# A change to a kernel

A Trainium2 kernel in raw Bass. Each change is traced through the code before it is run; then its result is given, and at the end why.

## The inputs

From the reference program:

~~~python
D_MODEL = 1024
BATCH = 1
SEQ = 256
DEPTH = 1
CHUNK = 64
N_META = 16
Q_BLOCK = 128
N_PAD = Q_BLOCK - N_META
PREFIX = N_PAD + N_META
MIX_WIDTH = D_MODEL
RET_HEADS = 4
RET_DV = (MIX_WIDTH // 2) // RET_HEADS
RET_DK = RET_DV // 2
FOX_HEADS = 8
FOX_DH = (MIX_WIDTH // 2) // FOX_HEADS
D_FF = 2816
CONV_W = 3
ROPE_BASE = 10000.0
EPS = 1e-6
NEG = -1e30
RET_QK = RET_HEADS * RET_DK
RET_V = RET_HEADS * RET_DV
FOX_W = FOX_HEADS * FOX_DH
SPLIT_POINTS = (RET_QK, 2 * RET_QK, 2 * RET_QK + RET_V, 2 * RET_QK + 2 * RET_V,
                2 * RET_QK + 2 * RET_V + FOX_W, 2 * RET_QK + 2 * RET_V + 2 * FOX_W,
                2 * RET_QK + 2 * RET_V + 3 * FOX_W)
IN_WIDTH = 2 * RET_QK + 2 * RET_V + 3 * FOX_W + FOX_HEADS
DEPTH_2 = 2
SB_HEADS = 8
SB_HEAD_DIM = 64
SB_WIDTH = SB_HEADS * SB_HEAD_DIM
CONV_CH = D_MODEL // 2
CONV_K = 31
NORM_EPS = 1e-6
LN_EPS = 1e-5
IN_SIZES = [SB_WIDTH, SB_WIDTH, SB_WIDTH, CONV_CH, CONV_CH, D_MODEL, D_MODEL]
def setup_inputs(seed=0):
    out = dict(first_inputs(seed))
    for name, value in second_inputs(seed + 1).items():
        if name != "x":
            out[name + "_2"] = value
    return out
def setup_inputs(seed=0):
    import zlib
    import numpy as np
    out = dict(_drawn_inputs(seed))
    spreads = {}
    factors = {'ret_norm_g': 5.411,
     'ffn_norm_g': 3.419,
     'conv_b': 5.02,
     'conv_b_2': 3.576,
     'conv_ln_b_2': 6.626}
    for name, (base, spread) in spreads.items():
        noise = np.random.default_rng([zlib.crc32(name.encode()), seed]).standard_normal(out[name].shape)
        drawn = base * np.exp(spread * noise) if base else spread * noise
        out[name] = __import__('jax').numpy.asarray(drawn.astype(out[name].dtype))
    for name, factor in factors.items():
        out[name] = (out[name] * factor).astype(out[name].dtype)
    return out
~~~

## The kernel

This version passes the check below. Parts that the changes do not touch are left out, as marked.

~~~python
from contextlib import ExitStack
import numpy as np
import concourse.bass as bass
from concourse import mybir
F32 = mybir.dt.float32
F32R = mybir.dt.float32r
ALU = mybir.AluOpType
ACT = mybir.ActivationFunctionType
P = 128
D = 1024
DC = D // P
SEQ, META = 256, 16
T = META + SEQ
FF = 2816
FC = FF // P
# ... lines 16 to 18 left out
SB_H, SB_DH = 8, 64
CONV_W, CONV_K = 3, 31
CC = 4
PAD = 112
EPS, LN_EPS, NEG = 1e-6, 1e-5, -1e30
# ... lines 24 to 26 left out
BLK = [(0, 128), (128, 256), (256, 272)]
SB_AT = [0, 272, 416]
SBW = 432
FOX_AT = [0, 128, 384]
FOXW = 656
RET_FROM = [0, 80, 208]
# ... lines 33 to 36 left out
L_UPA, L_DNA, L_MIX, L_AC, L_WO, L_UPB, L_DNB = 0, 11, 15, 24, 26, 28, 39
PER_LAYER = 43
N_UP, N_DN, N_WO, N_QKV1, N_MIX, N_AC = 11, 4, 2, 6, 9, 2
# ... lines 40 to 55 left out
for name, n in [("later", T), ("mask", FOXW), ("dist", RETW), ("cos", T), ("sin", T), ("prob", FOXW),
                ("probT", SBW), ("fvT", 3 * 512), ("decay", 2 * T), ("wff", 64), ("fbias", 8), ("ff", 24),
                ("lf", 24), ("fe", 24), ("rtok", 4), ("mx", 4), ("nmx", 4), ("rsum", 4), ("rinv", 4)]:
# ... lines 59 to 63 left out
SC2 = {}
for name, n in [("kpad", CC * 384), ("u", CC * (CONV_K - 1 + T)), ("y", CC * T), ("soft", SBW),
                ("keep", SBW), ("attn", SBW)]:
    SC2[name] = (o, n)
    o += n
SC2_N = o
o = SC2["y"][0]
for name, n in [("gate", 2 * (T + 2)), ("act", 2 * T), ("up", T), ("prod", 2 * T)]:
# ... lines 72 to 77 stand in the diff
def build(nc, hT, meta2, w8, w11, wff, fbias, prm_d, cst1_d, cst_d, outT):
    ctx = ExitStack()
    with ctx:
        def sb(name, shape, dt=F32):
            return ctx.enter_context(nc.sbuf_tensor(name, shape, dt))
        def sem(name):
            return ctx.enter_context(nc.semaphore(name))
        raw = sb("raw", [P, 4, S11])
        whi = sb("whi", [P, 4, S11], F32R)
        wlo = sb("wlo", [P, 4, S11], F32R)
        h = sb("h", [P, DC, T])
        xh = sb("xh", [P, DC, T], F32R)
        xl = sb("xl", [P, DC, T], F32R)
        ah = sb("ah", [P, FC, T], F32R)
        al = sb("al", [P, FC, T], F32R)
        proj = sb("proj", [P, 24, T])
        vT = sb("vT", [P, 3, 512])
# ... lines 95 to 98 left out
        acc = sb("acc", [P, T])
        sq = sb("sq", [P, 2, T])
        rinv = sb("rinv", [P, T])
# ... lines 102 to 105 left out
        unseen = cst[:, 3 * P:3 * P + SBW]
# ... lines 107 to 118 left out
        kpad = s2("kpad").rearrange("p (c n) -> p c n", c=CC)
        u = s2("u").rearrange("p (c n) -> p c n", c=CC)
        y = s2("y").rearrange("p (c n) -> p c n", c=CC)
        soft, keep, attn = s2("soft"), s2("keep"), s2("attn")
# ... lines 123 to 126 left out
        W = [ctx.enter_context(nc.psum_tensor(f"W{i}", [P, 512], F32)) for i in range(4)]
        X = [ctx.enter_context(nc.psum_tensor(f"X{i}", [P, 512], F32)) for i in range(4)]
# ... lines 129 to 131 left out
        mm_done = sem("mm_done")
        evac_done = sem("evac_done")
        xh_ready, xl_ready = sem("xh_ready"), sem("xl_ready")
# ... lines 135 to 155 left out
        glu_sig, u_ready, conv_step = (sem(x) for x in ("glu_sig", "u_ready", "conv_step"))
        v2_mm, v2_ready = sem("v2_mm"), sem("v2_ready")
        z_mm, soft_step, sp_step, keep_ready, cum_mm, arg_ready, attn_ready, o_mm, o_hi, o_lo = (
            sem(x) for x in ("z_mm", "soft_step", "sp_step", "keep_ready", "cum_mm", "arg_ready",
                             "attn_ready", "o_mm", "o_hi", "o_lo"))
        ln_step, ln_sum, ln_mm, ln_cent, ln_sq, ln_var, ln_sqrt, ln_rcp, ln_norm, ln_silu, s_hi, s_lo = (
            sem(x) for x in ("ln_step", "ln_sum", "ln_mm", "ln_cent", "ln_sq", "ln_var", "ln_sqrt", "ln_rcp", "ln_norm",
                             "ln_silu", "s_hi", "s_lo"))
        sig_ready, mix_ready, mix_hi, mix_lo = (
            sem(x) for x in ("sig_ready", "mix_ready", "mix_hi", "mix_lo"))
        out_ready, out_sent = sem("out_ready"), sem("out_sent")
        block = ctx.enter_context(nc.Block())
        POOL_ALL, SHARED = (0, 1, 2, 3), (0, 2)
        def ahead(j, own, nxt):
            return (0, 3, *own) if j == 0 else (1, j - 1, *nxt)
        K8A, K8S, K11 = (S8, POOL_ALL), (S8, SHARED), (S11, SHARED)
        @block.sync
        def _(sp):
# ... lines 174 to 210 left out
            sp.wait_ge(out_ready, DC)
# ... lines 212 to 214 left out
        def _(pool):
            def lo(g, j, cols):
                pool.wait_ge(hi_ready[j], g + 1)
                pool.tensor_tensor(wlo[:, j, 0:cols], raw[:, j, 0:cols], whi[:, j, 0:cols].bitcast(F32),
                                   ALU.subtract).then_inc(lo_ready[j], 1)
            def los(n, g, kind):
                cols, slots = kind
                with pool.Fori(0, n) as i:
                    for j in slots:
                        lo(g + i, j, cols)
            los(N_QKV1, G_QKV1, K8A)
            los(N_WO, G_WO1, K8S)
            los(N_UP, G_UP1, K8S)
            los(N_DN, G_DN1, K11)
            with pool.Fori(0, LAYERS) as l:
                g = G_LAYER + PER_LAYER * l
                los(N_UP, g + L_UPA, K8S)
                los(N_DN, g + L_DNA, K11)
                los(N_MIX, g + L_MIX, K8A)
                los(N_AC, g + L_AC, K8S)
                los(N_WO, g + L_WO, K8S)
                los(N_UP, g + L_UPB, K8S)
                los(N_DN, g + L_DNB, K11)
        @block.scalar
        def _(act):
            def hi(g, j, cols, first=False):
                act.wait_ge(raw_landed[j], 16 * g + 16)
                if not first:
                    act.wait_ge(mm_done, 4 * g + j - 3)
                act.activation(whi[:, j, 0:cols], raw[:, j, 0:cols], ACT.Copy).then_inc(hi_ready[j], 1)
            def hi_ahead(g, j, own, nxt):
                dg, slot, cols, _ = ahead(j, own, nxt)
                hi(g + dg, slot, cols, first=isinstance(g, int) and g + dg == 0)
            def warm_up(func):
                act.activation(warm[:, 1:2], warm[:, 0:1], func)
            def sqrt_stat(p):
                act.wait_ge(var_ready, p + 1)
                act.activation(rinv[:, :], rinv[:, :], ACT.Sqrt).then_inc(sqrt_ready, 1)
# ... lines 253 to 255 left out
            def square(p, m, b):
                act.activation(sq[:, b, :], h[:, bass.ds(m, 1), :], ACT.Square).then_inc(sq_ready, 1)
# ... lines 258 to 306 left out
            def fox_exp(hd):
                act.wait_ge(fl_max, hd + 1)
                for b, (a, e) in enumerate(BLK):
                    r = e - a
                    w = FOX_AT[b + 1] - FOX_AT[b] if b < 2 else T
                    ins = act.activation(prob[0:r, FOX_AT[b]:FOX_AT[b] + w], prob[0:r, FOX_AT[b]:FOX_AT[b] + w],
# ... lines 313 to 352 left out
            act.wait_ge(evac_done, 4 * N_QKV1)
            act.activation(proj[:, RG:RG + 4, :], proj[:, RG:RG + 4, :], ACT.Silu).then_inc(rg_ready, 1)
            act.wait_ge(rvar_ready, RET_H)
            act.activation(proj[:, RET_VAR:RET_VAR + 4, :], proj[:, RET_VAR:RET_VAR + 4, :],
                           ACT.Sqrt).then_inc(rsqrt_ready, 1)
            for hd in range(RET_H):
                act.wait_ge(ro_ready, hd + 1)
                act.activation(ah[:, hd, :], proj[:, RET_O + hd, :], ACT.Copy).then_inc(ro_hi, 1)
            out_proj(G_WO1, 1)
            sqrt_stat(1)
            ffn_up(G_UP1, 0, K8S, K11, conv=True)
            ffn_down(G_DN1, 2, K8S)
            sqrt_stat(2)
            for m in range(DC):
                act.wait_ge(trans_done, m + 2)
                act.wait_ge(acc_done, 8 * 3 + m - 1)
# ... lines 369 to 378 stand in the diff
                    act.activation(soft, soft, ACT.Ln, bias=1.0).then_inc(soft_step, 1)
                def weights(hd):
                    act.wait_ge(arg_ready, SB_H * l + hd + 1)
                    act.activation(attn, attn, ACT.Exp).then_inc(attn_ready, 1)
# ... lines 383 to 433 stand in the diff
                out_proj(ga + N_AC, p)
            with act.Fori(0, LAYERS) as l:
                g, p = G_LAYER + PER_LAYER * l, 4 + 3 * l
                sqrt_stat(p - 1)
                ffn_up(g + L_UPA, 1 + 2 * l, K8S, K11)
                ffn_down(g + L_DNA, p, K8A)
                sqrt_stat(p)
                mixer(g + L_MIX, l, p + 1)
                sqrt_stat(p + 1)
                ffn_up(g + L_UPB, 2 + 2 * l, K8S, K11)
                ffn_down(g + L_DNB, p + 2, K8S)
            sqrt_stat(3 + 3 * LAYERS)
        @block.vector
        def _(dve):
            def lo_ahead(g, j, own, nxt):
                dg, slot, cols, pools = ahead(j, own, nxt)
                if slot not in pools:
                    dve.wait_ge(hi_ready[slot], g + dg + 1)
                    dve.tensor_tensor(wlo[:, slot, 0:cols], raw[:, slot, 0:cols], whi[:, slot, 0:cols].bitcast(F32),
                                      ALU.subtract).then_inc(lo_ready[slot], 1)
            def norm_factor(p):
                dve.wait_ge(stat_mm, p + 1)
                dve.tensor_scalar(rinv[:, :], X[3][:, 0:T], 1.0 / D, EPS, ALU.mult, ALU.add).then_inc(var_ready, 1)
                dve.wait_ge(sqrt_ready, p + 1)
                dve.reciprocal(rinv[:, :], rinv[:, :]).then_inc(r_ready, 1)
            def scaled(out, bank, n, cols=(0, T)):
                dve.wait_ge(mm_done, n)
                return dve.tensor_tensor(out, W[bank][:, cols[0]:cols[1]], rinv[:, :], ALU.mult)
            def split_tail(p, m, b):
                dve.wait_ge(xh_ready, 8 * p + m + 1)
                dve.scalar_tensor_tensor(xl[:, bass.ds(m, 1), :], h[:, bass.ds(m, 1), :],
                                         prm[:, bass.ds(PRM_G + 8 * p + m, 1)],
                                         xh[:, bass.ds(m, 1), :].bitcast(F32), ALU.mult, ALU.subtract).then_inc(xl_ready, 1)
# ... lines 467 to 472 left out
                dve.tensor_tensor(acc[:, :], acc[:, :], sq[:, b, :], ALU.add).then_inc(acc_done, 1)
            def residual(p, m, b, bank, n, slabs, coef):
                dve.wait_ge(mm_done, n)
                dve.scalar_tensor_tensor(h[:, bass.ds(m, 1), :], W[bank][:, 0:T], coef, h[:, bass.ds(m, 1), :],
                                         ALU.mult, ALU.add).then_inc(evac_done, slabs)
                dve.wait_ge(evac_done, n)
                split_tail(p, m, b)
            def clear_sum():
                dve.memset(acc[:, :], 0.0).then_inc(acc_zero, 1)
            def ffn_up(g, f, p, own, nxt, conv=False):
                def group(i, own, nxt):
# ... lines 484 to 490 stand in the diff
                            scaled(gate[:, b, 2:T + 2], j, n).then_inc(evac_done, 1)
                        elif j % 2 == 0:
                            scaled(gate[:, b, 2:T + 2], j, n).then_inc(evac_done, 1)
                            dve.wait_ge(evac_done, n)
                            w = [prm[:, bass.ds(PRM_CW1 + CONV_W * c + k, 1)] for k in range(CONV_W)]
                            dve.tensor_scalar(actv[:, b, :], gate[:, b, 0:T], w[0], prm[:, bass.ds(PRM_CB1 + c, 1)],
                                              ALU.mult, ALU.add).then_inc(cv_step, 1)
                            dve.wait_ge(cv_step, 2 * c + 1)
                            dve.scalar_tensor_tensor(actv[:, b, :], gate[:, b, 1:T + 1], w[1], actv[:, b, :],
                                                     ALU.mult, ALU.add).then_inc(cv_step, 1)
                            dve.wait_ge(cv_step, 2 * c + 2)
                            dve.scalar_tensor_tensor(gate[:, b, 2:T + 2], gate[:, b, 2:T + 2], w[2], actv[:, b, :],
                                                     ALU.mult, ALU.add).then_inc(conv_ready, 1)
                        else:
                            scaled(upv, j, n).then_inc(evac_done, 1)
# ... lines 506 to 511 stand in the diff
                            dve.tensor_tensor(al[:, bass.ds(cc, 1), :], prod[:, j - 2, :],
                                              ah[:, bass.ds(cc, 1), :].bitcast(F32), ALU.subtract).then_inc(al_ready, 1)
                with dve.Fori(0, N_UP - 1) as i:
                    group(i, own, own)
                group(N_UP - 1, own, nxt)
            def ffn_down(g, p, nxt, coef):
                def group(i, nxt):
                    for j in range(4):
                        lo_ahead(g + i, j, K11, nxt)
# ... lines 521 to 542 left out
            def rows(b):
                return BLK[b][1] - BLK[b][0]
# ... lines 545 to 670 left out
            for hd in range(RET_H):
                dve.scalar_tensor_tensor(proj[:, RET_O + hd, :], proj[:, RET_O + hd, :], prm[:, PRM_RETG + hd:PRM_RETG + hd + 1],
                                         proj[:, RET_VAR + hd, :], ALU.mult, ALU.mult).then_inc(rn_step, 1)
            for hd in range(RET_H):
                dve.wait_ge(rn_step, 2 + hd)
                dve.tensor_tensor(proj[:, RET_O + hd, :], proj[:, RET_O + hd, :], proj[:, RG + hd, :],
                                  ALU.mult).then_inc(ro_ready, 1)
            for hd in range(RET_H):
                dve.wait_ge(ro_hi, hd + 1)
                dve.tensor_tensor(al[:, hd, :], proj[:, RET_O + hd, :], ah[:, hd, :].bitcast(F32),
                                  ALU.subtract).then_inc(ro_lo, 1)
# ... lines 682 to 685 left out
            ffn_up(G_UP1, 0, 1, K8S, K11, conv=True)
            ffn_down(G_DN1, 2, K8S, 1.0)
# ... lines 688 to 692 left out
            for m in range(DC):
                dve.scalar_tensor_tensor(h[:, m, META:T], h[:, m, META:T], prm[:, PRM_G + 16 + m:PRM_G + 17 + m],
                                         rinv[:, META:T], ALU.mult, ALU.mult).then_inc(trans_done, 1)
            for m in range(DC):
                dve.wait_ge(trans_done, m + 2)
                split_tail(3, m, m % 2)
            dve.memset(kpad[:, :, T:], 0.0).then_inc(zero_set, 1)
# ... lines 700 to 815 stand in the diff
                        ins = dve.tensor_tensor(proj[:, GCV + m, :], W[m % 4][:, 0:T], proj[:, GCV + m, :], ALU.mult)
                    ins.then_inc(evac_done, 1)
                    dve.wait_ge(evac_done, 4 * gb + j + 1)
                    for m in (2 * j, 2 * j + 1):
                        dve.tensor_tensor(proj[:, GSB + m, :], proj[:, GSB + m, :], proj[:, GCV + m, :],
                                          ALU.add).then_inc(mix_ready, 1)
                    for m in (2 * j, 2 * j + 1):
                        dve.wait_ge(mix_hi, DC * l + m + 1)
                        dve.tensor_tensor(al[:, DC + m, :], proj[:, GSB + m, :], ah[:, DC + m, :].bitcast(F32),
                                          ALU.subtract).then_inc(mix_lo, 1)
                out_proj(ga + N_AC, p)
# ... lines 827 to 839 left out
            for m in range(DC):
                dve.scalar_tensor_tensor(h[:, m, META:T], h[:, m, META:T], prm[:, PRM_G + 72 + m:PRM_G + 73 + m],
                                         rinv[:, META:T], ALU.mult, ALU.mult).then_inc(out_ready, 1)
        @block.tensor
        def _(pe):
# ... lines 845 to 847 left out
            def slab(g, j, rhs, out, at=0, start=True, stop=True, each=None):
                pe.wait_ge(lo_ready[j], g + 1)
                for k, (mh, ml) in enumerate(rhs):
# ... lines 851 to 855 left out
                    ins = pe.matmul(out, wlo[:, j, w], mh, start=False, stop=stop and k == len(rhs) - 1,
                                    skip_group_check=True)
                return ins
            X_RHS = [(xh[:, k, :], xl[:, k, :]) for k in range(DC)]
            A_RHS = [(ah[:, k, :], al[:, k, :]) for k in range(FC)]
            def stat(p):
                pe.wait_ge(acc_done, 8 * p + 8)
                pe.matmul(X[3][:, 0:T], ones, acc[:, :], start=True, stop=True, skip_group_check=True).then_inc(stat_mm, 1)
            def project(g, j, rhs, each=None, behind=3):
                emptied(4 * g + j - behind)
                slab(g, j, rhs, W[j][:, 0:T], each=each).then_inc(mm_done, 1)
# ... lines 867 to 892 left out
            def turn(out, c, src, b):
                a, e = BLK[b]
                if b < 2:
                    return pe.transpose(out[:, P * c:P * c + P], src[:, a:e], ident)
                return mm(out[0:16, P * c:P * c + P], src[:, a:e], ident, c == 0)
            def forget_logits():
# ... lines 899 to 901 left out
                for b, (a, e) in enumerate(BLK):
# ... lines 903 to 907 left out
                    ins = mm(X[2][0:r, 32 + b:33 + b], acc[:, a:e], ones[:, 0:1], False)
                ins.then_inc(ff_mm, 1)
            def fox_logits(hd):
# ... lines 911 to 918 left out
                def bias(out, b, m):
                    w = BLK[b][1]
                    for jb in range(b + 1):
                        a, e = BLK[jb]
                        lf = lf_s[0:e - a, 8 * jb + hd:8 * jb + hd + 1].to_broadcast([e - a, m])
                        ins = mm(out[:, a:w], lf, later[0:e - a, 0:w - a], False)
# ... lines 925 to 941 left out
            def fox_values(hd):
# ... lines 943 to 946 left out
                for b in range(3):
                    r = BLK[b][1] - BLK[b][0]
                    ins = mm(X[3][p0:p0 + 64, BLK[b][0]:T], fvT[0:r, b, 64 * hd:64 * hd + 64],
                             probT[0:r, SB_AT[b]:SB_AT[b] + T - BLK[b][0]], b == 0)
                ins.then_inc(fo_mm, 1)
            def ret_scores(hd):
# ... lines 953 to 958 left out
                for b in range(3):
# ... lines 960 to 962 left out
                    for half in range(2):
                        ins = mm(X[min(b, 1)][0:e - a, at:at + w], proj[p0:p0 + 32, ROTK + half, a:e],
                                 proj[p0:p0 + 32, ROTQ + half, RET_FROM[b]:T], b < 2 and half == 0)
                ins.then_inc(rs_mm, 1)
            def ret_values(hd):
# ... lines 968 to 972 left out
                for b in range(3):
                    r = BLK[b][1] - BLK[b][0]
                    ins = mm(X[2][:, RET_FROM[b]:T], vT[0:r, b, P * hd:P * hd + P],
# ... lines 976 to 985 left out
            for s in range(4 * N_QKV1):
# ... lines 987 to 992 left out
                if s == 11:
                    pe.wait_ge(evac_done, 12)
                    pe.wait_ge(var_ready, 1)
                    for b, bank in enumerate((0, 1, 3)):
                        for c in range(CC):
                            ins = turn(X[bank], c, proj[:, FV + c, :], b)
# ... lines 999 to 1005 left out
                if q in (8, 9):
                    pe.wait_ge(fl_max, FOX_H)
                    pe.wait_ge(evac_done, 20)
                    if q == 9:
                        pe.wait_ge(vt_ready, 4)
                    for b, bank in ((0, 0), (1, 1)) if q == 8 else ((2, 0),):
                        for c in range(CC):
                            ins = turn(X[bank], c, proj[:, RV + c, :], b)
                        ins.then_inc(vt_mm, 1)
# ... lines 1015 to 1022 left out
            ret_sums(2)
            ret_values(3)
            ret_sums(3)
            pe.wait_ge(fo_lo, CC)
            out_proj(G_WO1, A_RHS[CC:DC] + A_RHS[0:CC], (ro_lo, 0, CC))
            ffn_up(G_UP1, 1)
            ffn_down(G_DN1, 0)
            stat(2)
# ... lines 1031 to 1041 stand in the diff
                        ins = mm(X[bank][:, SB_AT[b]:SB_AT[b] + w], kpad[p0:p0 + 64, c, a:a + P],
                                 proj[p0:p0 + 64, QQ + c, a:T], b == 0)
                    ins.then_inc(z_mm, 1)
                def sums(hd):
                    bank = hd % 2
                    pe.wait_ge(keep_ready, SB_H * l + hd + 1)
                    for b in range(3):
                        for jb in range(b, 3):
                            r = BLK[jb][1] - BLK[jb][0]
                            w = T - P * jb
                            ins = mm(X[bank][:, SB_AT[b] + P * (jb - b):SB_AT[b] + P * (jb - b) + w],
                                     (trige if jb == b else ones)[0:r, :], keep[0:r, SB_AT[jb]:SB_AT[jb] + w], False)
                    ins.then_inc(cum_mm, 1)
                def values(hd):
                    c, p0 = hd // 2, 64 * (hd % 2)
                    pe.wait_ge(attn_ready, SB_H * l + hd + 1)
                    if hd == 0:
                        pe.wait_ge(v2_ready, 3 * l + 3)
                    elif p0 == 0:
                        pe.wait_ge(o_lo, CC * l + c)
                    for b in range(3):
                        r = BLK[b][1] - BLK[b][0]
# ... lines 1064 to 1094 stand in the diff
                def branch(ga, j, rhs):
                    emptied(4 * ga + j - 1)
# ... lines 1097 to 1108 stand in the diff
                out_proj(ga + N_AC, A_RHS[DC:2 * DC], (mix_lo, DC * l, 0), behind=(1, 2, 2, 3))
            with pe.Fori(0, LAYERS) as l:
                g, p = G_LAYER + PER_LAYER * l, 4 + 3 * l
                ffn_up(g + L_UPA, p - 1)
                ffn_down(g + L_DNA, 1 + 2 * l)
                mixer(g + L_MIX, l)
                ffn_up(g + L_UPB, p + 1)
                ffn_down(g + L_DNB, 2 + 2 * l)
            stat(3 + 3 * LAYERS)
def tiles(w, cols):
    k = w.shape[0] // P
    return w[:, cols].reshape(k, P, P).transpose(1, 0, 2).reshape(P, k * P)
def chunk_cols(start, n):
    return [np.arange(start + P * c, start + P * c + P) for c in range(n)]
def interleaved(a, b):
    return [x for pair in zip(a, b) for x in pair]
# ... lines 1125 to 1129 left out
def branch_slabs(w):
    cols = chunk_cols(0, DC)
# ... lines 1132 to 1134 left out
def constants():
# ... lines 1136 to 1138 left out
    unseen = np.ones((P, SBW))
    for b, (a, e) in enumerate(BLK):
        key, query = P * b + i[:, None], np.arange(P * b, T)[None, :]
# ... lines 1142 to 1159 left out
def kernel(**inputs):
# ... lines 1161 to 1165 left out
    order = chunk_cols(at[4], 12) + half_heads(at[0]) + half_heads(at[1]) + chunk_cols(at[2], 8)
    s8 = [tiles(w_in, c) for c in order]
    w_out = np.roll(a["w_out"][0], D // 2, axis=0)
    s8 += [tiles(w_out, c) for c in chunk_cols(0, DC)]
    s8 += [tiles(a["w_up"][0], c) for c in interleaved(chunk_cols(0, FC), chunk_cols(FF, FC))]
    s11 = down_slabs(a["w_down"][0])
    for l in range(LAYERS):
        for f in ("ffn1", "ffn2"):
# ... lines 1174 to 1181 stand in the diff
            s8 += up
            s11 += down_slabs(a[f + "_w_down_2"][l])
    s8 += s8[:4]
    gains = [a["attn_norm_g"][0], a["ffn_norm_g"][0], a["final_norm_g"]]
    for l in range(LAYERS):
        gains += [a["ffn1_norm_2"][l], a["mix_norm_2"][l], a["ffn2_norm_2"][l]]
    gains.append(a["final_norm_2"])
    prm = [chunked(g) for g in gains] + [chunked(a["ret_norm_g"][0])]
    prm.append(a["conv_w"][0].reshape(CONV_W, FC, P).transpose(2, 1, 0).reshape(P, FC * CONV_W))
    prm.append(chunked(a["conv_b"][0]))
    prm += [a["conv_w_2"][l].reshape(CONV_K, CC, P).transpose(2, 1, 0).reshape(P, CC * CONV_K) for l in range(LAYERS)]
# ... lines 1193 to 1214 left out
~~~

## The check

Each version is built for the chip and then run in the instruction-level simulator with its race detector on. The run must end, and the outputs must be finite and agree with the reference within bounds. A version can fail by a data race, a semaphore race, a deadlock, NaN or inf, wrong values, a read of memory that it has not written, or a refusal by the build. The simulator fills memory that was never written with NaN and refuses most reads of bytes that still belong to an earlier tile.

## Change 1, to the kernel above

~~~diff
--- before.py
+++ after.py
@@ -72,6 +72,25 @@
     SC2[name] = (o, n)
     o += n
 SC_N = max(SC1_N, SC2_N, o)
+G_GLU, G_V, G_QK = 8, 12, 20
+SB_FROM = 14
+LN_FROM = 28
+def tap_plan():
+    plan, done, last, n = [], [0] * CC, [None] * CC, 0
+    for s in range(4 * N_MIX):
+        room = 0 if s < 2 else 4 if s < G_GLU else 6 if s % 2 == 0 or s <= SB_FROM else 4
+        plan.append([])
+        while room and min(done) < CONV_K:
+            ready = [c for c in range(CC) if done[c] < CONV_K and s >= 2 * c + 2]
+            c = min(ready, key=lambda c: (done[c], c))
+            if not ready or (len(ready) == 1 and done[c] == CONV_K):
+                break
+            plan[-1].append((c, done[c], n, last[c]))
+            last[c], done[c], n, room = n, done[c] + 1, n + 1, room - 1
+    assert n == CC * CONV_K
+    return plan
+TAPS = tap_plan()
+print([len(x) for x in TAPS])
 FQ, FK, FV, RQ, RK, RV, RG = 0, 4, 8, 12, 14, 16, 20
 ROTQ, ROTK, RET_O, RET_VAR = 8, 10, 12, 0
 VV, QQ, GSB, GCV = 0, 4, 8, 16
@@ -369,10 +388,12 @@
                 split_x(3, m)
                 square(3, m, m % 2)
             def mixer(g, l, p):
-                def soften(hd, bank):
+                def soften(hd):
                     n = 3 * (SB_H * l + hd)
                     act.wait_ge(z_mm, SB_H * l + hd + 1)
-                    act.activation(soft, X[bank][:, 0:SBW], ACT.Abs).then_inc(soft_step, 1)
+                    if hd:
+                        act.wait_ge(keep_ready, SB_H * l + hd)
+                    act.activation(soft, X[hd % 2][:, 0:SBW], ACT.Abs).then_inc(soft_step, 1)
                     act.wait_ge(soft_step, n + 1)
                     act.activation(soft, soft, ACT.Exp, scale=-1.0).then_inc(soft_step, 1)
                     act.wait_ge(soft_step, n + 2)
@@ -383,51 +404,43 @@
                 def out_hi(c):
                     act.wait_ge(o_mm, SB_H * l + 2 * c + 2)
                     act.activation(ah[:, c, :], X[2][:, 0:T], ACT.Copy).then_inc(o_hi, 1)
-                for i in range(2):
-                    for j in range(4):
-                        hi_ahead(g + i, j, K8A, K8A)
-                        if j % 2:
-                            c = 2 * i + j // 2
-                            act.wait_ge(evac_done, 4 * (g + i) + j + 1)
-                            act.activation(proj[:, 4 + c, :], proj[:, 4 + c, :], ACT.Sigmoid).then_inc(glu_sig, 1)
-                for i in range(2, 5):
-                    for j in range(4):
-                        hi_ahead(g + i, j, K8A, K8A)
-                for i in range(4):
-                    for j in range(4):
-                        hi_ahead(g + 5 + i, j, K8A, K8A if i < 3 else K8S)
-                        if j == 0:
-                            if i:
-                                weights(2 * i - 1)
-                                out_hi(i - 1)
-                            soften(2 * i, 0)
-                        elif j == 2:
-                            weights(2 * i)
-                        elif j == 3:
-                            soften(2 * i + 1, 1)
+                for s in range(4 * N_MIX):
+                    hd, late = divmod(s - SB_FROM - 1, 2)
+                    if not late and 0 <= hd < SB_H:
+                        soften(hd)
+                    if not late and 1 <= hd <= SB_H:
+                        weights(hd - 1)
+                    if not late and hd >= 3 and hd % 2:
+                        out_hi((hd - 3) // 2)
+                    if s == LN_FROM + 3:
+                        for c in range(CC):
+                            act.wait_ge(ln_cent, CC * l + c + 1)
+                            act.activation(u[:, c, CONV_K - 1:], y[:, c, :], ACT.Square).then_inc(ln_sq, 1)
+                    if s == LN_FROM + 6:
+                        act.wait_ge(ln_var, l + 1)
+                        act.activation(acc[:, :], acc[:, :], ACT.Sqrt).then_inc(ln_sqrt, 1)
+                    hi_ahead(g + s // 4, s % 4, K8A, K8A)
+                    if s < G_GLU and s % 2:
+                        c = s // 2
+                        act.wait_ge(evac_done, 4 * g + s + 1)
+                        act.activation(proj[:, 4 + c, :], proj[:, 4 + c, :], ACT.Sigmoid).then_inc(glu_sig, 1)
+                    if s == G_GLU:
+                        act.preload_act_table_set("natural_log_exp_and_others")
                 ga = g + N_MIX
-                weights(SB_H - 1)
-                out_hi(CC - 1)
-                hi_ahead(ga, 0, K8S, K8S)
-                act.wait_ge(evac_done, 4 * ga)
-                act.activation(proj[:, GSB:GSB + DC, :], proj[:, GSB:GSB + DC, :], ACT.Sigmoid).then_inc(sig_ready, 1)
-                for c in range(CC):
-                    act.wait_ge(ln_cent, CC * l + c + 1)
-                    act.activation(u[:, c, CONV_K - 1:], y[:, c, :], ACT.Square).then_inc(ln_sq, 1)
-                act.activation(proj[:, GCV:GCV + DC, :], proj[:, GCV:GCV + DC, :], ACT.Sigmoid).then_inc(sig_ready, 1)
-                hi_ahead(ga, 1, K8S, K8S)
-                hi_ahead(ga, 2, K8S, K8S)
-                act.wait_ge(ln_var, l + 1)
-                act.activation(acc[:, :], acc[:, :], ACT.Sqrt).then_inc(ln_sqrt, 1)
-                hi_ahead(ga, 3, K8S, K8S)
+                hi_ahead(ga, 0, K8A, K8A)
                 for c in range(CC):
                     act.wait_ge(ln_norm, CC * l + c + 1)
                     act.activation(y[:, c, :], y[:, c, :], ACT.Silu, scale=prm[:, bass.ds(PRM_LNG + CC * l + c, 1)],
                                    bias=prm[:, bass.ds(PRM_LNB + CC * l + c, 1)]).then_inc(ln_silu, 1)
                     act.wait_ge(ln_silu, CC * l + c + 1)
                     act.activation(ah[:, CC + c, :], y[:, c, :], ACT.Copy).then_inc(s_hi, 1)
+                act.wait_ge(evac_done, 4 * ga)
+                for a in (GSB, GCV):
+                    act.activation(proj[:, a:a + DC, :], proj[:, a:a + DC, :], ACT.Sigmoid).then_inc(sig_ready, 1)
+                    hi_ahead(ga, 1 if a == GSB else 2, K8A, K8A)
+                hi_ahead(ga, 3, K8A, K8A)
                 for j in range(4):
-                    hi_ahead(ga + 1, j, K8S, K8S)
+                    hi_ahead(ga + 1, j, K8A, K8S)
                     for m in (2 * j, 2 * j + 1):
                         act.wait_ge(mix_ready, DC * l + m + 1)
                         act.activation(ah[:, DC + m, :], proj[:, GSB + m, :], ACT.Copy).then_inc(mix_hi, 1)
@@ -484,7 +497,6 @@
                     for j in range(4):
                         b, c = j // 2, 2 * i + j // 2
                         n = 4 * (g + i) + j + 1
-                        lo_ahead(g + i, j, own, nxt)
                         if j == 0:
                             dve.wait_ge(r_ready, p + 1)
                         if j % 2 == 0 and not conv:
@@ -506,6 +518,7 @@
                             dve.wait_ge(evac_done, n)
                             dve.wait_ge(act_ready, FC * f + c + 1)
                             dve.tensor_tensor(prod[:, b, :], actv[:, b, :], upv, ALU.mult).then_inc(prod_ready, 1)
+                        lo_ahead(g + i, j, own, nxt)
                         if j >= 2:
                             cc = 2 * i + j - 2
                             dve.wait_ge(ah_ready, FC * f + cc + 1)
@@ -700,116 +713,107 @@
             dve.memset(u[:, :, 0:CONV_K - 1], 0.0).then_inc(zero_set, 1)
             dve.wait_ge(zero_set, 7)
             def mixer(g, l, p):
-                def taps(k):
-                    for c in range(CC):
+                def taps(s):
+                    for c, k, own, before in TAPS[s]:
                         w = prm[:, bass.ds(PRM_CW2 + CC * CONV_K * l + CONV_K * c + k, 1)]
-                        n = CC * CONV_K * l + CC * k + c
-                        if isinstance(k, int) and k == 0:
+                        if k == 0:
                             dve.wait_ge(u_ready, CC * l + c + 1)
                             dve.tensor_scalar(y[:, c, :], u[:, c, 0:T], w, prm[:, bass.ds(PRM_CB2 + CC * l + c, 1)],
                                               ALU.mult, ALU.add).then_inc(conv_step, 1)
                         else:
-                            dve.wait_ge(conv_step, n - CC + 1)
+                            dve.wait_ge(conv_step, CC * CONV_K * l + before + 1)
                             dve.scalar_tensor_tensor(y[:, c, :], u[:, c, k:k + T], w, y[:, c, :], ALU.mult,
                                                      ALU.add).then_inc(conv_step, 1)
-                def keeps(hd, bank):
+                def keeps(hd):
                     n = SB_H * l + hd
                     dve.wait_ge(soft_step, 3 * n + 3)
-                    dve.scalar_tensor_tensor(keep, X[bank][:, 0:SBW], 0.0, soft, ALU.max, ALU.add).then_inc(sp_step, 1)
+                    if hd:
+                        dve.wait_ge(cum_mm, n)
+                    dve.scalar_tensor_tensor(keep, X[hd % 2][:, 0:SBW], 0.0, soft, ALU.max, ALU.add).then_inc(sp_step, 1)
                     dve.wait_ge(sp_step, n + 1)
                     dve.scalar_tensor_tensor(keep, unseen, 1.0, keep, ALU.subtract, ALU.mult).then_inc(keep_ready, 1)
-                def arguments(hd, bank):
+                def arguments(hd):
                     n = SB_H * l + hd
                     dve.wait_ge(cum_mm, n + 1)
-                    dve.scalar_tensor_tensor(attn, unseen, NEG, X[bank][:, 0:SBW], ALU.mult, ALU.add).then_inc(arg_ready, 1)
+                    if hd:
+                        dve.wait_ge(o_mm, n)
+                    dve.scalar_tensor_tensor(attn, unseen, NEG, X[hd % 2][:, 0:SBW], ALU.mult, ALU.add).then_inc(arg_ready, 1)
                 def out_lo(c):
                     dve.wait_ge(o_hi, CC * l + c + 1)
                     dve.tensor_tensor(al[:, c, :], X[2][:, 0:T], ah[:, c, :].bitcast(F32), ALU.subtract).then_inc(o_lo, 1)
-                for i in range(2):
-                    for j in range(4):
-                        c, n = 2 * i + j // 2, 4 * (g + i) + j + 1
-                        scaled(proj[:, c if j % 2 == 0 else 4 + c, :], j, n).then_inc(evac_done, 1)
-                        if j % 2:
+                ga = g + N_MIX
+                for s in range(4 * N_MIX):
+                    j, n = s % 4, 4 * g + s + 1
+                    hd, late = divmod(s - SB_FROM - 2, 2)
+                    if not late and 0 <= hd < SB_H:
+                        keeps(hd)
+                    if late and 0 <= hd < SB_H:
+                        arguments(hd)
+                    if s == LN_FROM:
+                        dve.wait_ge(conv_step, CC * CONV_K * (l + 1))
+                        dve.tensor_tensor(acc[:, :], y[:, 0, :], y[:, 1, :], ALU.add).then_inc(ln_step, 1)
+                        dve.tensor_tensor(sq[:, 0, :], y[:, 2, :], y[:, 3, :], ALU.add).then_inc(ln_step, 1)
+                        dve.wait_ge(ln_step, 5 * l + 2)
+                        dve.tensor_tensor(acc[:, :], acc[:, :], sq[:, 0, :], ALU.add).then_inc(ln_sum, 1)
+                    if s == LN_FROM + 2:
+                        dve.wait_ge(ln_mm, 2 * l + 1)
+                        dve.tensor_scalar(sq[:, 1, :], X[3][:, 0:T], 1.0 / (CC * P), None, ALU.mult).then_inc(ln_step, 1)
+                        dve.wait_ge(ln_step, 5 * l + 3)
+                        for c in range(CC):
+                            dve.tensor_tensor(y[:, c, :], y[:, c, :], sq[:, 1, :], ALU.subtract).then_inc(ln_cent, 1)
+                    if s == LN_FROM + 4:
+                        dve.wait_ge(ln_sq, CC * (l + 1))
+                        dve.tensor_tensor(acc[:, :], u[:, 0, CONV_K - 1:], u[:, 1, CONV_K - 1:], ALU.add).then_inc(ln_step, 1)
+                        dve.tensor_tensor(sq[:, 0, :], u[:, 2, CONV_K - 1:], u[:, 3, CONV_K - 1:], ALU.add).then_inc(ln_step, 1)
+                        dve.wait_ge(ln_step, 5 * l + 5)
+                        dve.tensor_tensor(acc[:, :], acc[:, :], sq[:, 0, :], ALU.add).then_inc(ln_sum, 1)
+                    if s == LN_FROM + 6:
+                        dve.wait_ge(ln_mm, 2 * l + 2)
+                        dve.tensor_scalar(acc[:, :], X[3][:, 0:T], 1.0 / (CC * P), LN_EPS, ALU.mult, ALU.add).then_inc(ln_var, 1)
+                    if s == LN_FROM + 7:
+                        dve.wait_ge(ln_sqrt, l + 1)
+                        dve.reciprocal(sq[:, 0, :], acc[:, :]).then_inc(ln_rcp, 1)
+                        dve.wait_ge(ln_rcp, l + 1)
+                        for c in range(CC):
+                            dve.tensor_tensor(y[:, c, :], y[:, c, :], sq[:, 0, :], ALU.mult).then_inc(ln_norm, 1)
+                    if s < G_GLU:
+                        c = s // 2
+                        scaled(proj[:, 4 + c if s % 2 else c, :], j, n).then_inc(evac_done, 1)
+                        if s % 2:
                             dve.wait_ge(glu_sig, CC * l + c + 1)
                             dve.tensor_tensor(u[:, c, CONV_K - 1:], proj[:, c, :], proj[:, 4 + c, :],
                                               ALU.mult).then_inc(u_ready, 1)
-                for k in range(3):
-                    taps(k)
-                for i in range(2, 5):
-                    for j in range(4):
-                        n = 4 * (g + i) + j + 1
-                        if i == 3:
-                            dve.wait_ge(mm_done, n)
-                            dve.scalar_tensor_tensor(proj[:, QQ + j, :], W[j][:, 0:T], SB_DH ** -0.5, rinv[:, :], ALU.mult,
-                                                     ALU.mult).then_inc(evac_done, 1)
-                        else:
-                            scaled(proj[:, VV + j, :] if i == 2 else kpad[:, j, 0:T], j, n).then_inc(evac_done, 1)
-                        taps(3 + 4 * (i - 2) + j)
-                        if i == 3 and j < 3:
-                            dve.wait_ge(v2_mm, 3 * l + j + 1)
-                            dve.tensor_copy(vT[0:rows(j), j, :], X[1 + j][0:rows(j), :]).then_inc(v2_ready, 1)
-                for i in range(4):
-                    for j in range(4):
-                        n = 4 * (g + 5 + i) + j + 1
-                        if j == 0 and i:
-                            arguments(2 * i - 1, 1)
-                        elif j == 1:
-                            keeps(2 * i, 0)
-                        elif j == 2:
-                            arguments(2 * i, 0)
-                        elif j == 3:
-                            keeps(2 * i + 1, 1)
-                        lo_ahead(g + 5 + i, j, K8A, K8A if i < 3 else K8S)
-                        scaled(proj[:, GSB + 4 * i + j, :], j, n).then_inc(evac_done, 1)
-                        taps(15 + 4 * i + j)
-                        if j == 0 and i:
-                            out_lo(i - 1)
-                ga = g + N_MIX
-                arguments(SB_H - 1, 1)
-                dve.wait_ge(conv_step, CC * CONV_K * (l + 1))
-                dve.tensor_tensor(acc[:, :], y[:, 0, :], y[:, 1, :], ALU.add).then_inc(ln_step, 1)
-                dve.tensor_tensor(sq[:, 0, :], y[:, 2, :], y[:, 3, :], ALU.add).then_inc(ln_step, 1)
-                dve.wait_ge(ln_step, 5 * l + 2)
-                dve.tensor_tensor(acc[:, :], acc[:, :], sq[:, 0, :], ALU.add).then_inc(ln_sum, 1)
-                out_lo(CC - 1)
-                lo_ahead(ga, 0, K8S, K8S)
-                dve.wait_ge(ln_mm, 2 * l + 1)
-                dve.tensor_scalar(sq[:, 1, :], X[3][:, 0:T], 1.0 / (CC * P), None, ALU.mult).then_inc(ln_step, 1)
-                dve.wait_ge(ln_step, 5 * l + 3)
-                for c in range(CC):
-                    dve.tensor_tensor(y[:, c, :], y[:, c, :], sq[:, 1, :], ALU.subtract).then_inc(ln_cent, 1)
+                    elif s < G_V:
+                        scaled(proj[:, VV + j, :], j, n).then_inc(evac_done, 1)
+                    elif s < G_QK and s % 2 == 0:
+                        dve.wait_ge(mm_done, n)
+                        dve.scalar_tensor_tensor(proj[:, QQ + (s - G_V) // 2, :], W[j][:, 0:T], SB_DH ** -0.5, rinv[:, :],
+                                                 ALU.mult, ALU.mult).then_inc(evac_done, 1)
+                    elif s < G_QK:
+                        scaled(kpad[:, (s - G_V) // 2, 0:T], j, n).then_inc(evac_done, 1)
+                    else:
+                        scaled(proj[:, GSB + s - G_QK, :], j, n).then_inc(evac_done, 1)
+                    if G_V < s <= G_V + 3:
+                        b = s - G_V - 1
+                        dve.wait_ge(v2_mm, 3 * l + b + 1)
+                        dve.tensor_copy(vT[0:rows(b), b, :], X[1 + b][0:rows(b), :]).then_inc(v2_ready, 1)
+                    taps(s)
+                    if late and hd >= 2 and hd % 2 == 0 and hd // 2 <= CC:
+                        out_lo(hd // 2 - 1)
                 def attn_gate(j):
                     for m in (2 * j, 2 * j + 1):
                         dve.wait_ge(mm_done, 4 * ga + j + 1)
                         dve.wait_ge(sig_ready, 2 * l + 1)
                         ins = dve.tensor_tensor(proj[:, GSB + m, :], W[m % 4][:, 0:T], proj[:, GSB + m, :], ALU.mult)
                     ins.then_inc(evac_done, 1)
-                attn_gate(0)
-                dve.wait_ge(ln_sq, CC * (l + 1))
-                dve.tensor_tensor(acc[:, :], u[:, 0, CONV_K - 1:], u[:, 1, CONV_K - 1:], ALU.add).then_inc(ln_step, 1)
-                dve.tensor_tensor(sq[:, 0, :], u[:, 2, CONV_K - 1:], u[:, 3, CONV_K - 1:], ALU.add).then_inc(ln_step, 1)
-                dve.wait_ge(ln_step, 5 * l + 5)
-                dve.tensor_tensor(acc[:, :], acc[:, :], sq[:, 0, :], ALU.add).then_inc(ln_sum, 1)
-                lo_ahead(ga, 1, K8S, K8S)
-                attn_gate(1)
-                dve.wait_ge(ln_mm, 2 * l + 2)
-                dve.tensor_scalar(acc[:, :], X[3][:, 0:T], 1.0 / (CC * P), LN_EPS, ALU.mult, ALU.add).then_inc(ln_var, 1)
-                lo_ahead(ga, 2, K8S, K8S)
-                attn_gate(2)
-                dve.wait_ge(ln_sqrt, l + 1)
-                dve.reciprocal(sq[:, 0, :], acc[:, :]).then_inc(ln_rcp, 1)
-                dve.wait_ge(ln_rcp, l + 1)
-                for c in range(CC):
-                    dve.tensor_tensor(y[:, c, :], y[:, c, :], sq[:, 0, :], ALU.mult).then_inc(ln_norm, 1)
-                lo_ahead(ga, 3, K8S, K8S)
-                attn_gate(3)
-                for c in range(CC):
-                    dve.wait_ge(s_hi, CC * l + c + 1)
-                    dve.tensor_tensor(al[:, CC + c, :], y[:, c, :], ah[:, CC + c, :].bitcast(F32),
+                for j in range(4):
+                    attn_gate(j)
+                    dve.wait_ge(s_hi, CC * l + j + 1)
+                    dve.tensor_tensor(al[:, CC + j, :], y[:, j, :], ah[:, CC + j, :].bitcast(F32),
                                       ALU.subtract).then_inc(s_lo, 1)
                 gb = ga + 1
                 for j in range(4):
-                    lo_ahead(gb, j, K8S, K8S)
+                    lo_ahead(gb, j, K8A, K8S)
                     for m in (2 * j, 2 * j + 1):
                         dve.wait_ge(mm_done, 4 * gb + j + 1)
                         dve.wait_ge(sig_ready, 2 * l + 2)
@@ -1031,11 +1035,10 @@
             def mixer(g, l):
                 def scores(hd):
                     c, p0, bank = hd // 2, 64 * (hd % 2), hd % 2
-                    if hd == 0:
-                        pe.wait_ge(evac_done, 4 * (g + 5))
-                    elif hd == 1:
+                    pe.wait_ge(evac_done, 4 * g + G_V + 2 * c + 2)
+                    if hd == 1:
                         pe.wait_ge(v2_ready, 3 * l + 3)
-                    else:
+                    elif hd >= 2:
                         pe.wait_ge(arg_ready, SB_H * l + hd - 1)
                     for b in range(3):
                         a, w = P * b, T - P * b
@@ -1064,31 +1067,6 @@
                         ins = mm(X[2][p0:p0 + 64, P * b:T], vT[0:r, b, 64 * hd:64 * hd + 64],
                                  attn[0:r, SB_AT[b]:SB_AT[b] + T - P * b], b == 0)
                     ins.then_inc(o_mm, 1)
-                for i in range(5):
-                    for j in range(4):
-                        project(g + i, j, X_RHS, each=(xl_ready, 8 * (4 + 3 * l), 0) if i == 0 and j == 0 else None)
-                        if i == 0 and j == 0:
-                            stat(4 + 3 * l)
-                        if i == 3 and j == 0:
-                            pe.wait_ge(evac_done, 4 * (g + 3))
-                            for b in range(3):
-                                for c in range(CC):
-                                    ins = turn(X[1 + b], c, proj[:, VV + c, :], b)
-                                ins.then_inc(v2_mm, 1)
-                for i in range(4):
-                    project(g + 5 + i, 0, X_RHS)
-                    if i:
-                        values(2 * i - 1)
-                    scores(2 * i)
-                    project(g + 5 + i, 1, X_RHS)
-                    sums(2 * i)
-                    project(g + 5 + i, 2, X_RHS)
-                    values(2 * i)
-                    scores(2 * i + 1)
-                    project(g + 5 + i, 3, X_RHS)
-                    sums(2 * i + 1)
-                ga = g + N_MIX
-                values(SB_H - 1)
                 def channel_sums(k):
                     pe.wait_ge(ln_sum, 2 * l + k)
                     mm(X[3][:, 0:T], ones, acc[:, :], True).then_inc(ln_mm, 1)
@@ -1097,12 +1075,31 @@
                     for half in range(2):
                         ins = slab(ga, j, rhs, W[(2 * j + half) % 4][:, 0:T], at=CC * half)
                     ins.then_inc(mm_done, 1)
-                channel_sums(1)
+                for s in range(4 * N_MIX):
+                    project(g + s // 4, s % 4, X_RHS, each=(xl_ready, 8 * (4 + 3 * l), 0) if s == 0 else None)
+                    if s == 0:
+                        stat(4 + 3 * l)
+                    if s == G_V:
+                        pe.wait_ge(evac_done, 4 * g + G_V)
+                        for b in range(3):
+                            for c in range(CC):
+                                ins = turn(X[1 + b], c, proj[:, VV + c, :], b)
+                            ins.then_inc(v2_mm, 1)
+                    hd, late = divmod(s - SB_FROM, 2)
+                    if not late and 2 <= hd < SB_H + 2:
+                        values(hd - 2)
+                    if not late and 1 <= hd < SB_H + 1:
+                        sums(hd - 1)
+                    if not late and 0 <= hd < SB_H:
+                        scores(hd)
+                    if s == LN_FROM + 1:
+                        channel_sums(1)
+                    if s == LN_FROM + 5:
+                        channel_sums(2)
+                ga = g + N_MIX
                 pe.wait_ge(o_lo, CC * l + CC)
                 for j in range(4):
                     branch(ga, j, A_RHS[0:CC])
-                    if j == 1:
-                        channel_sums(2)
                 pe.wait_ge(s_lo, CC * l + CC)
                 for j in range(4):
                     branch(ga + 1, j, A_RHS[CC:2 * CC])
@@ -1174,8 +1171,8 @@
             up = [tiles(w, c) for c in chunk_cols(0, FC) for w in (a[f + "_w_gate_2"][l], a[f + "_w_up_2"][l])]
             if f == "ffn2":
                 w = a["w_in_2"][l]
-                cols = (interleaved(chunk_cols(1536, 4), chunk_cols(2048, 4)) + chunk_cols(1024, 4) + chunk_cols(0, 8)
-                        + chunk_cols(2560, 16))
+                cols = (interleaved(chunk_cols(1536, 4), chunk_cols(2048, 4)) + chunk_cols(1024, 4)
+                        + interleaved(chunk_cols(0, 4), chunk_cols(512, 4)) + chunk_cols(2560, 16))
                 s8 += [tiles(w, c) for c in cols]
                 s8 += branch_slabs(a["w_attn_out_2"][l]) + branch_slabs(a["w_conv_out_2"][l])
                 s8 += [tiles(a["w_out_2"][l], c) for c in chunk_cols(0, DC)]
~~~

### Trace

1. Hunks in order.
   - Host constants: G_GLU, G_V, G_QK, SB_FROM, LN_FROM and `tap_plan`.
   - ACT mixer: one loop over 36 slabs, new `keep_ready` wait, `preload_act_table_set`; AC part uses `hi_ahead(ga, j, K8A, K8A)`, last group `K8A, K8S`.
   - DVE `ffn_up`: `lo_ahead` moved after the slab's evacuation.
   - DVE mixer: taps per slab, `cum_mm` and `o_mm` waits, layer norm inside the loop; the `lo_ahead(g + 5 + i, ...)` and `lo_ahead(ga, ...)` calls go, `lo_ahead(gb, j, K8A, K8S)` stays.
   - PE mixer: one loop; scores, sums, values, channel sums at fixed slabs; banks X[0..3].
   - Host: QK columns interleaved.

2. Does the tap plan end? Slabs 2 to 7 give 24 taps, 8 to 14 give 42 (66). Then 4 and 6 alternate: 15 to 24 give 50 (116), 25 gives 4 (120), 26 gives the last 4 of 124. The assertion holds and LN_FROM = 28 comes after. Channel c first appears at slab 2c+2, and `u_ready` for c is raised by DVE in slab 2c+1. A tap waits `before + 1`, the count through that channel's previous tap, and DVE issues taps in order. Closed.

3. Is the column order consistent? Slabs 12 to 19 alternate Q chunk and K chunk on the host; DVE writes `QQ + (s - G_V) // 2` on even s and `kpad` on odd s. Slab 12 is Q0, 13 is K0, 19 is K3. `scores(hd)` waits `4 * g + G_V + 2 * c + 2`: for hd=0 that is 4g+14, both of Q0 and K0; for hd=7 it is 4g+20, all eight. Closed.

4. Attention chain, first trip. PE after project(14) issues scores(0) into X[0]; ACT at s=15 softens it; DVE at s=16 runs keeps(0); PE at s=16 runs sums(0) and then scores(1) into X[1]; DVE at s=17 runs arguments(0); ACT at s=17 runs soften(1), then weights(0); PE at s=18 runs values(0). Can ACT stalling at s=17 starve PE of project(18)? The hi for slab 18 is issued by `hi_ahead` at s=15 (j=3, slot 2 of the next group), so no cycle.
   Middle trip, hd=3: scores at s=20, soften at 21, keeps at 22, sums at 22, arguments at 23, weights(3) at 23, values(3) at 24. Last, hd=7: scores at 28, values(7) at 32, `out_hi(3)` at 33, `out_lo(3)` at 33. All lie inside 36 slabs.

5. Can the single `soft`, `keep`, `attn` buffers be overwritten early? `soft` is rewritten after `keep_ready` of the previous head, raised by the op after the one that reads it. `keep` is rewritten after `wait_ge(cum_mm, n)`, `attn` after `wait_ge(o_mm, n)`. X[hd % 2] is rewritten by scores(hd) only after `arg_ready` hd-1 (i.e. head hd-2 read). X[2] for the next head pair waits `o_lo`. X[1] and X[2] are cleared of V transposes by `v2_ready` 3. No unordered access is seen here.

6. Layer norm: DVE sums at 28, PE channel_sums(1) at 29, DVE centre at 30, ACT squares at 31, DVE sums at 32, PE at 33, DVE and ACT at 34, DVE reciprocal at 35. Each consumer comes at the same or a later slab than its producer, and slab 35's hi and Pool's lo do not depend on DVE. The squares overwrite `u` only after DVE has waited for all of `conv_step`. No cycle.

7. `ffn_up`: does moving `lo_ahead` back stall PE? At j=0 DVE makes slot 3 of the same group (the shared split leaves slots 1 and 3 to DVE) after evacuating slab 0; PE needs it at slab 3. At j=2 it makes slot 1 of the next group after evacuating slab 2. The evacuations wait for slabs 0 and 2, which precede the needs. ACT's lines inside `ffn_up` are left out, so the wait on `act_ready` is not fully closed, but it sits at j=1 and 3, where no DVE lo is due.

8. The removed `lo_ahead` calls: who now makes wlo for the AC slabs? `lo_ahead` acts only `if slot not in pools`, with POOL_ALL = (0,1,2,3) and SHARED = (0,2). The old mixer had, at i=3, j=2, K8S for the next group: slot 1 of ga by DVE. `lo_ahead(ga, 0, K8S, K8S)` gave slot 3 of ga, `lo_ahead(ga, 2, ...)` slot 1 of gb, and `lo_ahead(gb, 0, K8S, K8S)` slot 3 of gb.
   In the new code none of the first three exists, and `lo_ahead(gb, 0, K8A, K8S)` looks at slot 3 against POOL_ALL and does nothing. The first remaining action is at j=2: slot 1 of gb+1.

9. Does Pool take over? Its line is `los(N_AC, g + L_AC, K8S)`, and no hunk touches the Pool block. `los` runs `for j in slots` with SHARED, so it makes only slots 0 and 2 for both AC groups. ACT's `hi_ahead` drops the pools entry of `ahead` and writes only whi.

10. Follow it with numbers. In layer 0, ga = G_LAYER + 24. After the nine mixer groups, Pool and DVE have raised `lo_ready[1]` to ga. PE runs `branch(ga, 0, ...)`, satisfied by Pool's slot 0. `branch(ga, 1, ...)` calls `slab`, which starts with `pe.wait_ge(lo_ready[j], g + 1)`: `lo_ready[1]` must be ga+1.
    Could a later increment meet it? Pool's next slot-1 lo is in a K8A group: the next layer's mixer, behind Pool work that needs `hi_ready` of later groups. ACT raises those only as `mm_done` advances. DVE's next is `lo_ahead(gb, 2, K8A, K8S)`, reached only after `attn_gate(1)`, which waits `mm_done` ≥ 4ga+2, raised by the stalled branch itself. The Trainium skill's overview page says engines have their own streams and meet only through semaphores, so nothing else releases PE.

11. Could `lo_ready[1]` already be ahead? Each group raises each slot once: K8A by Pool, K8S and K11 by Pool on 0 and 2 and DVE on 1 and 3. Waits of `g + 1` in the passing code fix that count, so it is exactly ga.

12. Remaining risk: `preload_act_table_set` is a builder method not defined in the printed lines; the Trainium skill names the set "natural_log_exp_and_others", which fits Exp and Ln. No reason for refusal is visible.

13. Weighing: attention, taps and norm close on their waits. The missing low parts for slots 1 and 3 of the AC groups stop PE on every schedule, in the first layer, before any output is sent. The forecast is a hang at `branch(ga, 1, ...)`.

Verdict before the run: it deadlocks (chance of passing: 3 in 100).

### Result

The version deadlocked.

~~~text
DeadlockException: Deadlock detected!
simulate(): machine quiescent with 41 timeline(s) still parked — deadlock:
  core 0 I-10670: parked on SemWait { wait: SyncWait { sync_type: semaphore, id: 109, ant_name: Some("lo_ready1"), wait_mode: sem_ge_reg, wait_value: None, wait_reg: Some("SP_tmp_428") }, receive_overhead_ns: 0 }
  core 0 I-2161: parked on SemWait { wait: SyncWait { sync_type: semaphore, id: 101, ant_name: Some("raw_landed1"), wait_mode: sem_ge_reg, wait_value: None, wait_reg: Some("Activation_tmp_2149") }, receive_overhead_ns: 4 }
  core 0 I-5346: parked on SemWait { wait: SyncWait { sync_type: semaphore, id: 112, ant_name: Some("mm_done"), wait_mode: sem_ge_reg, wait_value: None, wait_reg: Some("DVE_tmp_5343") }, receive_overhead_ns: 11 }
  core 0 I-793: parked on SemWait { wait: SyncWait { sync_type: semaphore, id: 106, ant_name: Some("hi_ready2"), wait_mode: sem_ge_reg, wait_value: None, wait_reg: Some("Pool_tmp_788") }, receive_overhead_ns: 35 }
  core 0 I-9541: parked on SemWait { wait: SyncWait { sync_type: semaphore, id: 109, ant_name: Some("lo_ready1"), wait_mode: sem_ge_reg, wait_value: None, wait_reg: Some("PE_tmp_9511") }, receive_overhead_ns: 29 }
[cut]
~~~

## Trying a fix

Steps 8 to 10 found this fault: `lo_ready1` in the message is the semaphore of `branch(ga, 1, ...)`, on which PE and SP park. The mixer hands both AC groups to Pool as `K8A`; Pool's own `los(N_AC, ...)` line must follow, which covers slots 1 and 3.

~~~diff
--- before.py
+++ after.py
@@ -251,5 +251,5 @@
                 los(N_DN, g + L_DNA, K11)
                 los(N_MIX, g + L_MIX, K8A)
-                los(N_AC, g + L_AC, K8S)
+                los(N_AC, g + L_AC, K8A)
                 los(N_WO, g + L_WO, K8S)
                 los(N_UP, g + L_UPB, K8S)
~~~

Pool then raises each slot once for `ga` and `gb`. DVE resumes with slot 1 of `gb + 1` at `lo_ahead(gb, 2, K8A, K8S)`, after `hi_ready`, which ACT raises behind PE's use of slot 1 of `gb`, so the handover is ordered. `K8A` and `K8S` share the width `S8`. The first run never got past the first branches, so a race or wrong value behind them could still show; the printed waits there close, which favours a pass. Chance of passing: 87 in 100.

The patched version passed the check.

The pass confirms the handover to Pool for both AC groups in every layer the check runs, and that no race or wrong value behind them shows; the patched version was not run on a chip. The patch cures the fault and gives up no part of the change. In the forecast, "never got past the first branches" is inferred, since the register values are not printed. Giving DVE back its `lo_ahead` calls for slots 1 and 3 of `ga` and `gb` would supply the same counts, but it would take back that part of the change; this was not run.

## Why change 1 failed

The rule is the code's: PE's `slab` waits for `lo_ready[j]` at `g + 1`, so each slot of a group needs one increment, from Pool or from DVE. Before the change, both sides named the AC groups `K8S`, and DVE's calls supplied what Pool's loop skipped. A chip would hang too (not run): the Trainium skill's page on debugging hangs names unsatisfiable semaphore waits as a cause.

The trace in hindsight. The trace's verdict was right. Steps 8 to 10 decided it, on printed lines; step 11 infers its exact count from the passing code, since DVE's `out_proj` is left out.
Step 1, "`lo_ahead(gb, j, K8A, K8S)` stays": the old call was `lo_ahead(gb, j, K8S, K8S)`; step 8 has this right.
Step 6, "slab 35's hi and Pool's lo do not depend on DVE": ACT issues that hi at s=32, behind its `ln_cent` wait at s=31, which DVE raises. The order still holds, since DVE raises it at s=30.
Step 7 rested on left-out ACT lines. The patched version's pass settles, for the simulator, the doubts of steps 7 and 12.

To carry over. When a change alters which engine prepares a slot in one engine's calls, list for every group and slot who still increments its ready semaphore, including the loops of engines that the diff does not touch.
